# A change to a kernel

A Trainium2 kernel in raw Bass. Each change is traced through the code before it is run; then its result is given, and at the end why.

## The inputs

From the reference program:

~~~python
D_MODEL = 1024
BATCH = 1
SEQ = 1024
DEPTH = 2
HEAD_DIM = 64
ROPE_THETA = 10000.0
RMS_EPS = 1e-6
MIX_HALF = D_MODEL // 2
A_HEADS = MIX_HALF // HEAD_DIM
A_KV_HEADS = 2
IDX_HEADS = 8
IDX_DIM = 64
DSA_TOPK = 256
Q_BLOCK = 128
B_HEAD_DIM = 128
B_HEADS = MIX_HALF // B_HEAD_DIM
B_CHUNK = 64
C_WIDTH = MIX_HALF
C_BLOCKS = 8
C_BLOCK_W = C_WIDTH // C_BLOCKS
CONV_WIDTH = 4
RG_C = 8.0
D_HEADS = MIX_HALF // HEAD_DIM
D_KV_HEADS = 2
WINDOW = 128
MLP_HIDDEN = 4 * D_MODEL
N_EVEN = (DEPTH + 1) // 2
N_ODD = DEPTH // 2
EVEN_SPLITS = (A_HEADS * HEAD_DIM, A_KV_HEADS * HEAD_DIM, A_KV_HEADS * HEAD_DIM,
               IDX_HEADS * IDX_DIM, IDX_DIM, IDX_HEADS,
               MIX_HALF, MIX_HALF, MIX_HALF, MIX_HALF)
ODD_SPLITS = (C_WIDTH, C_WIDTH, D_HEADS * HEAD_DIM, D_KV_HEADS * HEAD_DIM, D_KV_HEADS * HEAD_DIM)
kernel_name = 'hybrid_dsa_hgrn2_rglru_swa_trunk'
~~~

The reference program's inputs, by name, type and shape:

~~~text
x: float32 [1, 1024, 1024]
positions: int32 [1, 1024]
norm_mix_g: float32 [2, 1024]
norm_mlp_g: float32 [2, 1024]
even_w_in: float32 [1, 1024, 3400]
even_w_out: float32 [1, 1024, 1024]
a_q_norm_g: float32 [1, 64]
a_k_norm_g: float32 [1, 64]
b_lb_logits: float32 [2, 512]
b_out_norm_g: float32 [1, 128]
odd_w_in: float32 [1, 1024, 1792]
odd_w_out: float32 [1, 1024, 1024]
c_conv_w: float32 [1, 4, 512]
c_conv_b: float32 [1, 512]
c_rgate_w: float32 [1, 8, 64, 64]
c_rgate_b: float32 [1, 512]
c_igate_w: float32 [1, 8, 64, 64]
c_igate_b: float32 [1, 512]
c_lambda: float32 [1, 512]
d_q_norm_g: float32 [1, 64]
d_k_norm_g: float32 [1, 64]
d_sinks: float32 [1, 8]
mlp_w_up: float32 [2, 1024, 4096]
mlp_w_down: float32 [2, 4096, 1024]
~~~

## The kernel

This version passes the check below. Parts that the changes do not touch are left out, as marked.

~~~python
from contextlib import ExitStack
import math
import numpy as np
import concourse.bass as bass
from concourse import mybir
ALU = mybir.AluOpType
ACT = mybir.ActivationFunctionType
AX_X = mybir.AxisListType.X
F32 = mybir.dt.float32
F32R = mybir.dt.float32r
BF16 = mybir.dt.bfloat16
F16 = mybir.dt.float16
# ... lines 13 to 16 left out
P = 128
S = 1024
D = 1024
T = S // P
KC = D // P
HT = S // 2
HID = 4 * D
HD = 64
# ... lines 25 to 27 left out
BIG = 1e30
MLP_GROUP = 4
MLP_ITERS = HID // P // MLP_GROUP
S_UNITS, S_SUMS, S_ITERS = 4 + 7, 4 * 7, MLP_ITERS - 1
# ... lines 32 to 36 left out
R_GMIX, R_GMLP, R_CONVB, R_RB, R_IB, R_LAM, R_CONVW, R_LB, R_GB, R_AQ, R_AK, R_DQ, R_DK = (
    0, 16, 32, 36, 40, 44, 48, 64, 72, 73, 74, 75, 76)
N_ROWS = 77
# ... lines 40 to 49 left out
    def link(self, instruction):
        self.wait(self.mark(instruction))
def build(nc, a, inv_freq, out):
    with ExitStack() as ctx:
        base = (nc.sbuf_base + 31) // 32 * 32
        KB = 1024
        def at(name, off, shape, dt=F32):
            return nc.alloc_sbuf_tensor_at(name, shape, dt, offset=base + off)
        def sem(name):
            return ctx.enter_context(nc.semaphore(name))
        R_H, R_WH, R_WL, R_RAW, R_X, R_U, R_C = 0, 64 * KB, 96 * KB, 128 * KB, 136 * KB, 168 * KB, 200 * KB
        M1, M2 = R_WH + 16 * KB, R_WL + 16 * KB
        h_hi = at("h_hi", R_H, [P, KC, S], F32R)
        h_lo = at("h_lo", R_H + 32 * KB, [P, KC, S], F32R)
        w_hi = at("w_hi", R_WH, [P, 8, 1024], F32R)
        w_lo = at("w_lo", R_WL, [P, 8, 1024], F32R)
        w_raw = at("w_raw", R_RAW, [P, 2, 1024])
        x = at("x_res", R_X, [P, T, D])
        u_hi = at("u_hi", R_U, [P, MLP_GROUP, S], F32R)
        u_lo = at("u_lo", R_U + 16 * KB, [P, MLP_GROUP, S], F32R)
# ... lines 70 to 84 left out
        ident, head_ones, rot = const("ident", 128), const("head_ones", 128), const("rot", 128)
        lmask = at("lmask", co[0], [P, 7, P], I8)
        cbias = const("cbias", 256)
        cT = const("cT", N_ROWS)
# ... lines 89 to 92 left out
        lb, oml = const("lb", 4), const("oml", 4)
# ... lines 94 to 96 left out
        mx, es = const("mx", 32), const("es", 24)
# ... lines 98 to 105 left out
        SCOFF = [0, 128]
        for q in range(2, T + 1):
            SCOFF.append(SCOFF[-1] + q * P)
        score = at("score", R_X, [P, SCOFF[T]])
# ... lines 110 to 119 left out
        tkc, tkb, cnt, kth, sfl, thr, need, keep = (
# ... lines 121 to 132 stand in the diff
        t2 = at("t2", M2 + 8 * KB, [P, 2, HT])
# ... lines 134 to 143 left out
        QS0 = at("QS0", R_H + 24 * KB, [P, 2, 2, 512], F32R)
        PH0 = at("PH0", R_H + 48 * KB, [P, 3, 512], F32R)
        PF0, PL0 = ([at(f"{n}0_{i}", R_H + (54 + 2 * i) * KB, [P, 512], dt) for i in range(3)]
# ... lines 147 to 162 stand in the diff
        klT = at("klT", R_U + 12 * KB, [P, 512])
        St = at("St", R_U + 14 * KB, [P, 512])
        ek = at("ek", R_C, [P, 512])
        qe = at("qe", R_C + 2 * KB, [P, 512])
# ... lines 167 to 188 left out
        ps = ctx.enter_context(nc.psum_tensor("ps", [P, 8, 512], F32))
        signs = at("signs", R_X, [P, 1024], I8)
        scr_v = nc.dram_tensor("scr_v", (P, T, 512), F32, kind="Internal").ap()
        scr_g = nc.dram_tensor("scr_g", (P, 4, S), F32, kind="Internal").ap()
# ... lines 193 to 214 left out
        U_OUT0 = len(MIX0)
# ... lines 216 to 221 left out
        def slot_of(n):
            if n < U_OUT0:
                return n % 4
            if n < U_MLP0:
                return n - U_OUT0
            if n < U_MIX1:
                return LAST_SLOTS[n - U_MIX1] if n >= U_MIX1 - 8 else None
            if n < U_OUT1:
                return (n - U_MIX1) % 4
            if n < U_MLP1:
                return (n - U_OUT1) % 4
            return LAST_SLOTS[n - U_ALL] if n >= U_ALL - 8 else None
# ... lines 234 to 260 left out
        w_hi_ready, w_ready = sem("w_hi_ready"), sem("w_ready")
        x_landed = [sem(f"x_landed{t}") for t in range(T)]
        own_act, own_dve, own_pool = sem("own_act"), sem("own_dve"), sem("own_pool")
# ... lines 264 to 276 stand in the diff
        iq_moved = [sem("iq_moved0"), sem("iq_moved1")]
        sg_saved = [sem("sg_saved0"), sem("sg_saved1")]
        att = {n: sem(n) for n in (
            "k_hi", "k_lo", "v_hi", "v_lo", "blanks", "q_turned", "q_scaled", "q_hi", "q_lo",
            "mx_done", "mx_read", "m_ready", "diag_ready", "st_done", "p_hi", "p_lo", "pv_done",
            "o_copied", "o_norm", "o_hi", "o_lo")}
        sink_arg, sink_exp, x_saved = (sem(n) for n in ("sink_arg", "sink_exp", "x_saved"))
        z_turned, z_inverted, z_spread = (sem(n) for n in ("z_turned", "z_inverted", "z_spread"))
        rq_spread, forget_ready = sem("rq_spread"), sem("forget_ready")
        q_copied = [[sem(f"q_copied{l}_{i}") for i in range(n)] for l, n in enumerate((2, 3))]
        hg = {n: sem("hg_" + n) for n in (
            "diff", "exp", "prod", "att", "att_read", "kl_arg", "kl_exp", "kl", "kl_turned", "klT", "qe_exp", "qe",
            "last_exp", "o", "o_sq", "o_ss", "o_sd", "o_norm", "o_turned", "o_full", "o_hi", "o_lo", "s_done",
            "s_ready")}
        chunk_moved = [sem(f"chunk_moved{i}") for i in range(4)]
# ... lines 292 to 298 stand in the diff
        HG_SLOTS = 7 * T + R_LOW + 1
# ... lines 300 to 305 stand in the diff
            return t.rearrange("p (h c) -> p h c", h=4)
        H_MIX0 = 0
# ... lines 308 to 314 stand in the diff
        ROPE1 = [(k, j, hf) for k, j, _ in MIX1 if k in ("dq", "dk") for hf in range(2)]
        def rope_index(layer, kind, j, hf):
            return ROPE0.index((kind, j, hf)) if layer == 0 else len(ROPE0) + ROPE1.index((kind, j, hf))
        def sq_index(layer, kind, j, hf):
            order = [r for r in (ROPE0, ROPE1)[layer] if r[0] in ("aq", "ak", "dq", "dk")]
            return 10 * layer + order.index((kind, j, hf))
        def unit_used(n):
# ... lines 322 to 328 stand in the diff
            if n < U_OUT1:
# ... lines 330 to 369 left out
        OC_FIRST, OC_SUMS, OC_TILES = 8, 16, (4, 5, 6, 7, 0, 1, 2, 3)
# ... lines 371 to 406 left out
        def block_outputs(layer, q, g=None):
# ... lines 408 to 517 left out
        def _(pool):
# ... lines 519 to 526 left out
            def split_high(n, extra=None):
                pool.wait_ge(raw_landed[n % 2], landed[n])
                for used in last_uses(n):
                    pool.wait_ge(*used)
                if extra is not None:
                    pool.wait_ge(*extra)
                k = slot_of(n)
                g.tensor_scalar(w_hi[:, k, :], w_raw[:, n % 2, :], 1.0, None, ALU.mult).then_inc(w_hi_ready, 1)
            def split_low(n):
                k = slot_of(n)
                pool.wait_ge(w_hi_ready, n + 1)
                g.tensor_tensor(w_lo[:, k, :], w_raw[:, n % 2, :], w_hi[:, k, :].bitcast(F32),
                                ALU.subtract).then_inc(w_ready, 1)
# ... lines 540 to 597 left out
            def spread_scales(layer, q):
# ... lines 599 to 603 left out
                g.tensor_scalar(rqb[layer][:, q % 2, :].rearrange("p (h c) -> p h c", c=HD),
                                rq[:, 8 * q:8 * q + 8].unsqueeze(2).to_broadcast((P, 8, HD)),
                                1.0, None, ALU.mult).then_inc(rq_spread, 1)
# ... lines 607 to 616 stand in the diff
# ... lines 617 to 624 left out
            def attention(layer, PF, PH, PL, diag):
                Z = EARLIER[layer]
                def diagonal(u):
# ... lines 628 to 633 left out
# ... lines 634 to 642 stand in the diff
# ... lines 643 to 648 left out
                    if u is not None and u % 2:
                        q = u // 2
                        dst = block_outputs(layer, q)
                        pool.wait_ge(att["o_hi"], Z["o_hi"] + q + 1)
                        g.tensor_tensor(h_lo[dst], o_den[dst], h_hi[dst].bitcast(F32), ALU.subtract) \
                            .then_inc(att["o_lo"], 1)
# ... lines 655 to 697 stand in the diff
# ... lines 698 to 708 left out
            pool.wait_ge(v_turned, N_VALUES)
            attention(1, PF1, PH1, PL1, diag1)
            split_mlp(1)
# ... lines 712 to 719 stand in the diff
        def _(act):
            own = Count(act, own_act)
            s = nc.scalar
            def norm(phase):
                def high(t):
                    for b in range(2):
# ... lines 726 to 738 stand in the diff
                    act.wait_ge(*x_ready(phase, t))
                    own.link(s.activation(h_lo[:, :, t * P:(t + 1) * P], x[:, t, :].rearrange("p (k c) -> p k c", k=KC),
# ... lines 741 to 963 left out
            def round_weights(n):
                if n in (4, U_MIX1 + 4):
                    act.wait_ge(w_ready, n)
                act.wait_ge(raw_landed[n % 2], landed[n])
                for used in last_uses(n):
                    act.wait_ge(*used)
                s.activation(w_hi[:, slot_of(n), :], w_raw[:, n % 2, :], ACT.Copy).then_inc(w_hi_ready, 1)
# ... lines 971 to 1017 left out
            for kind, j, _ in MIX0[11:]:
# ... lines 1019 to 1022 left out
                for hf in range(2):
# ... lines 1024 to 1026 left out
                    if kind == "bi":
# ... lines 1028 to 1032 left out
                        s.activation(tmpB[:, 1, :], ps[:, 5, :], ACT.Copy).then_inc(v_ready, 1)
                        nv += 1
                        nb += 1
                        act.wait_ge(v_ready, nv)
# ... lines 1037 to 1045 stand in the diff
                        if j >= 1:
                            act.wait_ge(sg_saved[hf], 16 * j)
                        s.activation(tmpB[:, hf, :], src, ACT.Silu).then_inc(proj_free, 1)
# ... lines 1049 to 1057 left out
            act.wait_ge(proj_free, H_MLP0)
            attention(0, qT, QS0, kT, KS0, va, VH0, PF0, PH0)
# ... lines 1060 to 1071 stand in the diff
                    tk, B = slice(c * P, (c + 1) * P), 1 << l
                    e = cl[:, n % RING, :].rearrange("p (b j) -> p b j", j=2 * B)
# ... lines 1074 to 1076 left out
                    if l == L_KL_EXP:
                        act.wait_ge(hg["kl_arg"], c + 1)
                        s.activation(ek[:], ek[:], ACT.Exp, scale=-1.0).then_inc(hg["kl_exp"], 1)
# ... lines 1080 to 1090 stand in the diff
                            act.wait_ge(hg["s_done"], c)
                        s.activation(klT[:], ps[:, 4, :], ACT.Copy).then_inc(hg["klT"], 1)
# ... lines 1093 to 1102 left out
                        .then_inc(hg["o_sd"], 1)
# ... lines 1104 to 1113 stand in the diff
            act.wait_ge(down_done, G_OUT1)
# ... lines 1115 to 1175 left out
        def _(dve):
# ... lines 1177 to 1190 left out
            def norm_low(phase, t):
                for b in range(2):
                    dve.wait_ge(n_hi, 16 * phase + 2 * t + b + 1)
# ... lines 1194 to 1221 stand in the diff
            dve.wait_ge(gain_landed, 16)
# ... lines 1223 to 1386 left out
            for n in range(LEVELS):
# ... lines 1388 to 1415 left out
                else:
                    link(v.tensor_scalar(need[:, lg], tkc[:, lg], -1.0, -0.5, ALU.mult, ALU.add))
                    for q in LONG:
# ... lines 1419 to 1421 left out
                        part = slice(SCOFF[q], SCOFF[q] + (q + 1) * P)
                        link(v.scalar_tensor_tensor(out=low_keys[q][:], in0=halves(score[:, part], I16, 1), scalar=need[:, i:i + 1],
# ... lines 1424 to 1432 stand in the diff
            link(v.tensor_tensor(thr[:, 0:NB], tkb[:, 0:NB], sfl[:, 0:NB], ALU.mult))
            v.memset(need[:], 0.0).then_inc(thr_ready, 1)
            dve.wait_ge(thr_ready, 1)
            def choose_keys(q, part):
# ... lines 1437 to 1449 left out
                if part == 3:
                    link(v.scalar_tensor_tensor(out=blk, in0=blk, scalar=thr[:, i:i + 1], in1=eq,
# ... lines 1452 to 1458 stand in the diff
                    dve.wait_ge(att["q_hi"], Z["q_hi"] + 2 * q + 2)
# ... lines 1460 to 1575 left out
            attention(0, qT, QS0, QL0, kT, KS0, va, VH0, VL0, identb0, nearb0)
            dve.wait_ge(b_ready, 8)
# ... lines 1578 to 1599 stand in the diff
                    dve.wait_ge(hg["last_exp"], d + 1)
                    dve.wait_ge(hg["o"], d + 1)
                    for h in range(4):
                        hs = slice(h * P, (h + 1) * P)
# ... lines 1604 to 1613 left out
                    v.tensor_reduce(ss[:, 0:4], heads(ps[:, 7, :]), AX_X, ALU.add).then_inc(hg["o_ss"], 1)
                d = after_chunk(n, R_NORM)
# ... lines 1616 to 1636 stand in the diff
                    if l == 0:
# ... lines 1638 to 1643 left out
                        if c == 0:
                            dve.wait_ge(masks_ready, 7)
                    i = 8 * c + l + 1
                    dve.wait_ge(hg["att"], i + 1)
# ... lines 1648 to 1654 stand in the diff
                    dve.wait_ge(u_hi_ready, 7 * i + (u0 + (2, 1, 3)[k]))
                    o = S_OPERAND[k]
                    v.tensor_tensor(uo_lo[o][:], source, uo_hi[o][:].bitcast(F32), ALU.subtract).then_inc(u_ready, 1)
# ... lines 1658 to 1756 left out
            add_and_norm(3, G_OUT1 + 16)
            mlp_by_halves(1)
# ... lines 1759 to 1765 stand in the diff
            def turn(phase, t):
                bufs = XN[phase]
                buf = bufs[t % len(bufs)]
                pe.wait_ge(n_xn, 8 * phase + t + 1)
                for b in range(2):
# ... lines 1771 to 1777 stand in the diff
                (ah, al), (bh, bl) = lhs, rhs
                t_.matmul(out_, ah, bh, start=first, stop=False)
                t_.matmul(out_, ah, bl, start=False, stop=False)
                return t_.matmul(out_, al, bh, start=False, stop=last)
            def project(p, slot, hf, between=None):
                for k in range(KC):
                    if between is not None:
                        between(k)
                    ws, hs = slice(k * P, (k + 1) * P), slice(hf * HT, (hf + 1) * HT)
# ... lines 1787 to 1789 left out
            def project_unit_half(p, n, hf, between=None):
                if hf == 0:
                    pe.wait_ge(w_ready, n + 1)
# ... lines 1793 to 1814 stand in the diff
                pe.wait_ge(w_ready, n0 + 8)
                pe.wait_ge(x_added, g0)
                pe.wait_ge(att["o_copied"], 4 * T)
                for t in range(T + 2):
                    if t < T:
# ... lines 1820 to 1826 stand in the diff
                h0, g0, n0, u0, _, _ = mlp_base(layer)
                with pe.Fori(0, S_ITERS) as i:
# ... lines 1829 to 1853 left out
            def down_last(layer, turns=None):
                _, g0, n0, u0, _, _ = mlp_base(layer)
                g1, n1, u1 = g0 + S_SUMS * S_ITERS, n0 + S_UNITS * S_ITERS, u0 + 7 * S_ITERS
                pe.wait_ge(w_ready, n1 + 8)
                pe.wait_ge(u_ready, u1 + 7)
# ... lines 1859 to 1865 stand in the diff
                r = rope_index(layer, kind, j, hf)
                pe.wait_ge(proj_free, p + 1)
# ... lines 1868 to 2071 left out
            for n in range(HG_SLOTS):
                c, l = divmod(n, 7)
                if c < T:
                    tk = slice(c * P, (c + 1) * P)
                    for i in ([8 * c] if l == 0 else []) + [8 * c + l + 1]:
# ... lines 2077 to 2094 stand in the diff
                        ins.then_inc(hg["kl_turned"], 1)
                d = after_chunk(n, R_OUT)
                if d is not None:
                    pe.wait_ge(hg["att_read"], 8 * (d + 1))
                    pe.wait_ge(hg["qe"], d + 1)
# ... lines 2100 to 2127 stand in the diff
            pe.wait_ge(proj_free, H_MIX1)
# ... lines 2129 to 2191 left out
~~~

## The check

Each version is built for the chip and then run in the instruction-level simulator with its race detector on. The run must end, and the outputs must be finite and agree with the reference within bounds. A version can fail by a data race, a semaphore race, a deadlock, NaN or inf, wrong values, a read of memory that it has not written, or a refusal by the build. The simulator fills memory that was never written with NaN and refuses most reads of bytes that still belong to an earlier tile.

## Change 1, to the kernel above

~~~diff
--- before.py
+++ after.py
@@ -121,12 +121,13 @@
             small(n, 8, I32 if n == "keep" else F32) for n in ("tkc", "tkb", "cnt", "kth", "sfl", "thr", "need", "keep"))
         qT = at("qT", R_U, [P, 4, S])
         iqT = at("iqT", R_U + 16 * KB, [P, 4, S])
-        kf = at("kf", R_U + 16 * KB, [P, 4, S])
+        kf, qf = at("kf", M1, [P, T, 512]), at("qf", M2, [P, T, 512])
+        KQ = (M2 - M1) // 4
+        kq = at("kq", M1, [P, 2 * (KQ + HD)])
         cosT = at("cosT", M1, [P, S])
         sinT = at("sinT", M1 + 4 * KB, [P, S])
         rl = at("rl", M1 + 8 * KB, [P, 2, HT])
-        bT = at("bT", M1, [P, 4, S])
-        qf = at("qf", M2, [P, 4, S])
+        bT = at("bT", R_U + 16 * KB, [P, 4, S])
         vtmp = at("vtmp", M2 + 12 * KB, [P, HT])
         xg = at("xg", M2, [P, 2, HT])
         sq = at("sq", M2 + 4 * KB, [P, 2, HT])
@@ -147,16 +148,12 @@
                     for n, dt in (("PF", F32), ("PL", F32R)))
         o_sum, o_den = at("o_sum", R_H, [P, KC, S]), at("o_den", R_H + 32 * KB, [P, KC, S])
         QL0 = at("QL0", R_U, [P, 4, S], F32R)
-        rqb = [at("rqb0", M1 + 12 * KB, [P, 2, 512]), at("rqb1", R_X + 28 * KB, [P, 2, 512])]
+        rqb = [at("rqb0", R_U + 16 * KB, [P, 2, 512]), at("rqb1", R_X + 28 * KB, [P, 2, 512])]
         VH0, VL0 = (at(n, R_X + o * KB, [P, T, 3, HD], F32R) for n, o in (("VH0", 18), ("VL0", 24)))
         diag0 = at("diag0", R_H + 60 * KB, [P, 3, 512], BF16)
         identb0 = at("identb0", R_X + 30 * KB, [P, P + 2], BF16)
         nearb0 = at("nearb0", R_X, [P, 2 * P], BF16)
         chosen = {q: at(f"chosen{q}", R_X + 4 * SCOFF[q - 1], [P, (q + 1) * P], BF16) for q in range(2, T)}
-        vB = at("vB", R_X, [P, T, 512])
-        sbg = at("sbg", R_X + 16 * KB, [P, 4, S])
-        qh = at("qh", R_H + 16 * KB, [P, 4, S])
-        bh = at("bh", R_H + 48 * KB, [P, 4, S])
         RING = 4
         cl = at("cl", R_U, [P, RING, 512])
         acc = at("acc", R_U + 8 * KB, [P, 2, 512])
@@ -264,13 +261,13 @@
         (const_landed, cs_saved, cs_landed, consts_built, tables_arg, tables_ready, ct_turned, ct_ready, small_arg,
          small_exp, n_sd, n_xn, n_turned, n_hi, n_lo, proj_done, proj_free, down_done, x_added, u_hi_ready, u_squared, u_ready,
          rot_done, rot_read, rope_done, sq_used, sdq_ready, sdk_ready, rq_ready, iw_turned, iw_ready, ik_copied,
-         v_turned, v_ready, sc_done, sc_read, sc_added, thr_ready, level_ready, level_counted, signs_back, gain_landed, vb_saved, lf_ready, b_ready, vb_landed, sg_landed, keys_chosen,
+         v_turned, v_ready, sc_done, sc_read, sc_added, thr_ready, level_ready, level_counted, signs_back, gain_landed, vb_saved, lf_ready, b_ready, keys_chosen,
          masks_ready, gw_zero, gw_landed, conv_done, gate_done, gate_read, a_ready, frac_ready, root_ready, oc_ready,
          oc_hi, oc_lo, out_saved) = (sem(n) for n in (
              "const_landed cs_saved cs_landed consts_built tables_arg tables_ready ct_turned ct_ready small_arg "
              "small_exp n_sd n_xn n_turned n_hi n_lo proj_done proj_free down_done x_added u_hi_ready u_squared u_ready "
              "rot_done rot_read rope_done sq_used sdq_ready sdk_ready rq_ready iw_turned iw_ready ik_copied "
-             "v_turned v_ready sc_done sc_read sc_added thr_ready level_ready level_counted signs_back gain_landed vb_saved lf_ready b_ready vb_landed sg_landed keys_chosen "
+             "v_turned v_ready sc_done sc_read sc_added thr_ready level_ready level_counted signs_back gain_landed vb_saved lf_ready b_ready keys_chosen "
              "masks_ready gw_zero gw_landed conv_done gate_done gate_read a_ready frac_ready root_ready oc_ready "
              "oc_hi oc_lo out_saved").split())
         ik_hi, ik_lo, iq_hi, iq_lo = (sem(n) for n in ("ik_hi", "ik_lo", "iq_hi", "iq_lo"))
@@ -292,7 +289,7 @@
         block = ctx.enter_context(nc.Block())
         N_CONST_DMAS = 16
         N_VALUES = 2 * (1 + 4 + 1)
-        L_KL_ARG, L_KL_EXP, L_KL_PROD, L_KL_TURN, L_KL_COPY = 0, 2, 3, 3, 6
+        L_KL_ARG, L_KL_EXP, L_KL_PROD, L_KL_TURN, L_KL_COPY = 0, 2, 3, 4, 6
         L_QE_EXP, L_QE_PROD, L_LAST, L_SPLIT = 4, 5, 6, 6
         R_OUT, R_SQUARE, R_STATE, R_ROOT, R_NORM, R_TURN, R_GATE, R_HIGH, R_LOW = 1, 4, 5, 6, 7, 6, 9, 10, 11
         READ_LAG = 3
@@ -300,6 +297,16 @@
         def after_chunk(n, r):
             c, rem = divmod(n - r - 7, 7)
             return c if rem == 0 and 0 <= c < T else None
+        def chunk_values(t, c):
+            return t[:, 4:8, c * P:(c + 1) * P]
+        def of_chunk(t, c):
+            return t[:, c, :].rearrange("p (h c) -> p h c", h=4)
+        def by_chunks(t, j, hf):
+            return t[:, 4 * hf:4 * hf + 4, j * P:(j + 1) * P]
+        def in_chunks(ap):
+            return ap.rearrange("p (c t) -> p c t", c=4)
+        OA_SLOTS = [7 * c + l for c in range(2, T) for l in (0, 2)] + [7 * T + l for l in (0, 2, 4, 5)]
+        OA_LAG = 3
         def chunk_landed(c):
             return chunk_moved[min(c, 2) + c // 4], 32 * (1, 1, 2, 4)[min(c, 2) + c // 4]
         def heads(t):
@@ -308,7 +315,7 @@
         H_MLP0 = 2 * len(MIX0)
         H_MIX1 = H_MLP0 + 2 * MLP_GROUP * MLP_ITERS
         H_MLP1 = H_MIX1 + 2 * len(MIX1)
-        G_OUT0, G_MLP0 = 0, 16
+        G_OUT0, G_MLP0 = 0, 32
         G_OUT1 = G_MLP0 + MLP_SUMS
         G_MLP1 = G_OUT1 + 32
         ROPE0 = [(k, j, hf) for k, j, _ in MIX0 if k in ("iq", "ik", "aq", "ak") for hf in range(2)]
@@ -322,7 +329,7 @@
             if n < U_OUT0:
                 return proj_done, 2 * n + 2
             if n < U_MLP0:
-                return down_done, G_OUT0 + 16
+                return down_done, G_OUT0 + (16 if n < U_OUT0 + 4 else 32)
             if n < U_MIX1:
                 j = n - (U_MIX1 - 8)
                 return (proj_done, H_MLP0 + 8 * S_ITERS + 2 * j + 2) if j < 4 else (down_done, G_OUT1)
@@ -607,10 +614,11 @@
             def forget(j, hf):
                 tk = slice(hf * HT, (hf + 1) * HT)
                 pool.wait_ge(proj_free, 2 * (15 + j) + hf + 1)
-                if j == 3 and hf == 0:
+                if j == 0 and hf == 0:
                     pool.wait_ge(att["q_turned"], T)
-                own.link(g.tensor_scalar(bT[:, j, tk], kf[:, j, tk], oml[:, j:j + 1], lb[:, j:j + 1], ALU.mult, ALU.add))
-                g.tensor_scalar(kf[:, j, tk], bT[:, j, tk], -1.0, 1.0, ALU.mult, ALU.add).then_inc(forget_ready, 1)
+                k, f = by_chunks(kf, j, hf), in_chunks(bT[:, j, tk])
+                own.link(g.tensor_scalar(f, k, oml[:, j:j + 1], lb[:, j:j + 1], ALU.mult, ALU.add))
+                g.tensor_scalar(k, f, -1.0, 1.0, ALU.mult, ALU.add).then_inc(forget_ready, 1)
             for n in range(U_OUT0 + 4):
                 if 4 <= n < U_OUT0:
                     split_low(n)
@@ -634,9 +642,23 @@
                     for h in range(4):
                         ins = g.tensor_scalar(diag[:, u % 3, h * P:(h + 1) * P], ident[:], m[:, h:h + 1], None, ALU.mult)
                     ins.then_inc(att["diag_ready"], 1)
+                def level_mask(l):
+                    if l == 0:
+                        pool.wait_ge(att["mx_read"], 1)
+                    B = 1 << l
+                    v = lmask[:, l, :].rearrange("p (b j) -> p b j", j=2 * B)
+                    own.link(g.memset(lmask[:, l, :], 1.0))
+                    own.link(g.memset(v[:, :, 0:B], 0.0))
+                    own.link(g.affine_select(out=v, in_=v, compare_op=ALU.is_ge, fill=0.0, base=B - 1,
+                                             pattern=[[2 * B, P // (2 * B)], [0, 2 * B]], channel_multiplier=-1))
+                    g.affine_select(out=v, in_=v, compare_op=ALU.is_ge, fill=0.0, base=0,
+                                    pattern=[[-2 * B, P // (2 * B)], [0, 2 * B]],
+                                    channel_multiplier=1).then_inc(masks_ready, 1)
                 for u in range(2):
                     diagonal(u)
                 for n in range(STEPS[layer]):
+                    if layer == 0 and n % 4 == 2 and n // 4 < 7:
+                        level_mask(n // 4)
                     if n < len(TILES[layer]):
                         pool.wait_ge(att["p_hi"], Z["p_hi"] + n + 1)
                         g.tensor_tensor(PL[n % 3][:], PF[n % 3][:], PH[:, n % 3, :].bitcast(F32), ALU.subtract) \
@@ -655,43 +677,23 @@
                     if layer == 1 and oc_unit(n) is not None:
                         split_low(oc_unit(n))
             attention(0, PF0, PH0, PL0, diag0)
-            pool.wait_ge(keys_chosen, T - 2)
-            for l in range(7):
-                B = 1 << l
-                v = lmask[:, l, :].rearrange("p (b j) -> p b j", j=2 * B)
-                own.link(g.memset(lmask[:, l, :], 1.0))
-                own.link(g.memset(v[:, :, 0:B], 0.0))
-                own.link(g.affine_select(out=v, in_=v, compare_op=ALU.is_ge, fill=0.0, base=B - 1,
-                                         pattern=[[2 * B, P // (2 * B)], [0, 2 * B]], channel_multiplier=-1))
-                g.affine_select(out=v, in_=v, compare_op=ALU.is_ge, fill=0.0, base=0,
-                                pattern=[[-2 * B, P // (2 * B)], [0, 2 * B]],
-                                channel_multiplier=1).then_inc(masks_ready, 1)
             for n in range(7 * T):
                 c, l = divmod(n, 7)
                 tk, B = slice(c * P, (c + 1) * P), 1 << l
-                e = cl[:, n % RING, :].rearrange("p (h b j) -> p h b j", h=4, j=2 * B)
-                keys = kf[:, :, tk].rearrange("p h (b j) -> p h b j", j=2 * B)
-                queries = qh[:, :, tk].rearrange("p h (b j) -> p h b j", j=2 * B)
+                e = cl[:, n % RING, :].rearrange("p (m s j) -> p m s j", s=2, j=B)
+                pairs = kq[:, 0:2 * (KQ + B)].rearrange("p (s r) -> p s r", s=2)[:, :, c * 512:(c + 1) * 512]
+                mixed = pairs.rearrange("p s (m j) -> p m s j", j=2 * B)[:, :, :, 0:B]
                 pool.wait_ge(hg["exp"], 2 * n + 2)
-                g.tensor_tensor(e[:, :, :, 0:B], e[:, :, :, 0:B], keys[:, :, :, 0:B], ALU.mult) \
-                    .then_inc(hg["prod"], 1)
-                g.tensor_tensor(e[:, :, :, B:2 * B], e[:, :, :, B:2 * B], queries[:, :, :, B:2 * B], ALU.mult) \
-                    .then_inc(hg["prod"], 1)
+                g.tensor_tensor(e, e, mixed, ALU.mult).then_inc(hg["prod"], 1)
                 if l == L_KL_PROD:
                     pool.wait_ge(hg["kl_exp"], c + 1)
-                    g.tensor_tensor(heads(ek[:]), heads(ek[:]), kf[:, :, tk], ALU.mult).then_inc(hg["kl"], 1)
+                    g.tensor_tensor(ek[:], ek[:], kf[:, c, :], ALU.mult).then_inc(hg["kl"], 1)
                 if l == L_QE_PROD:
                     pool.wait_ge(hg["qe_exp"], c + 1)
-                    g.tensor_tensor(heads(qe[:]), heads(qe[:]), qh[:, :, tk], ALU.mult).then_inc(hg["qe"], 1)
-                if l == L_SPLIT:
-                    unit = U_OUT0 + 4 + c // 2
-                    if c == 0:
-                        for c_ in range(T):
-                            pool.wait_ge(*chunk_landed(c_))
-                    if c % 2 == 0:
-                        split_high(unit)
-                    else:
-                        split_low(unit)
+                    g.tensor_tensor(qe[:], qe[:], qf[:, c, :], ALU.mult).then_inc(hg["qe"], 1)
+                if l == L_SPLIT and c >= 2 and c % 2:
+                    split_low(U_OUT0 + 4 + c // 2 - 1)
+            split_low(U_OUT0 + 7)
             pool.wait_ge(hg["att_read"], 8 * T)
             window_and_causal_masks().then_inc(consts_built, 1)
             split_mlp(0)
@@ -712,8 +714,12 @@
         def x_ready(phase, t):
             if phase == 0:
                 return x_landed[t], 16
-            g0 = {1: G_OUT0, 2: G_MLP0 + S_SUMS * S_ITERS, 3: G_OUT1 + 16}[phase]
+            g0 = {1: G_OUT0 + 16, 2: G_MLP0 + S_SUMS * S_ITERS, 3: G_OUT1 + 16}[phase]
             return x_added, g0 + 2 * t + 2
+        def first_bank(phase):
+            return 0 if phase == 1 else 4
+        def turned_bank(phase, t, b):
+            return 4 - first_bank(phase) + (2 * t + b) % 4
         GAIN = [R_GMIX, R_GMLP, R_GMIX + 8, R_GMLP + 8]
         XN = [[xn, xn2], [xn, xn2], [xn], [xn, xn2]]
         @block.scalar
@@ -726,13 +732,13 @@
                         act.wait_ge(n_turned, phase * 16 + 2 * t + b + 1)
                         if phase == 0:
                             s.activation(h_hi[:, 4 * b:4 * b + 4, t * P:(t + 1) * P],
-                                         ps[:, (2 * t + b) % 4, :].rearrange("p (k c) -> p k c", k=4), ACT.Copy) \
+                                         ps[:, turned_bank(phase, t, b), :].rearrange("p (k c) -> p k c", k=4), ACT.Copy) \
                                 .then_inc(n_hi, 1)
                             continue
                         for k in range(4):
                             kc = 4 * b + k
                             ins = s.activation(h_hi[:, kc, t * P:(t + 1) * P],
-                                               ps[:, (2 * t + b) % 4, k * P:(k + 1) * P], ACT.Identity,
+                                               ps[:, turned_bank(phase, t, b), k * P:(k + 1) * P], ACT.Identity,
                                                scale=cT[:, GAIN[phase] + kc:GAIN[phase] + kc + 1])
                         ins.then_inc(n_hi, 1)
                 for t in range(T):
@@ -1037,9 +1043,9 @@
                         act.dma_start(scr_v[:, 4 * hf:4 * hf + 4, j * P:(j + 1) * P],
                                       tmpB[:, 1, :].rearrange("p (t c) -> p t c", t=4)).then_inc(vb_saved, 16)
                     if kind == "bq":
-                        s.activation(qf[:, j, tk], src, ACT.Silu).then_inc(proj_free, 1)
+                        s.activation(by_chunks(qf, j, hf), in_chunks(src), ACT.Silu).then_inc(proj_free, 1)
                     if kind == "bf":
-                        s.activation(kf[:, j, tk], src, ACT.Sigmoid).then_inc(proj_free, 1)
+                        s.activation(by_chunks(kf, j, hf), in_chunks(src), ACT.Sigmoid).then_inc(proj_free, 1)
                     if kind == "bg":
                         if j == 0 and hf == 0:
                             act.wait_ge(vb_saved, 16 * nb)
@@ -1060,12 +1066,17 @@
             act.wait_ge(att["o_lo"], T)
             act.wait_ge(b_ready, 8)
             for c in range(T):
-                tk = slice(c * P, (c + 1) * P)
-                act.dma_start(bh[:, :, tk], bT[:, :, tk]).then_inc(chunk_landed(c)[0], 16)
-                act.dma_start(qh[:, :, tk], qf[:, :, tk]).then_inc(chunk_landed(c)[0], 16)
-                if c == 1:
-                    act.dma_start(vB[:], scr_v).then_inc(vb_landed, 16)
-                    act.dma_start(sbg[:], scr_g).then_inc(sg_landed, 16)
+                act.dma_start(chunk_values(o_sum, c), heads(scr_v[:, c, :])).then_inc(chunk_landed(c)[0], 16)
+                act.dma_start(chunk_values(o_den, c), scr_g[:, :, c * P:(c + 1) * P]).then_inc(chunk_landed(c)[0], 16)
+            for t in range(T):
+                act.dma_start(x[:, t, :], a["x"][0, t * P:(t + 1) * P, :]).then_inc(x_landed[t], 16)
+            def round_last(i):
+                c = 2 * i + 1
+                act.wait_ge(hg["prod"], 7 * c + 7)
+                act.wait_ge(hg["kl"], c + 1)
+                act.wait_ge(hg["qe"], c + 1)
+                act.wait_ge(hg["att"], 8 * c + 1)
+                round_weights(U_OUT0 + 4 + i)
             for n in range(HG_SLOTS):
                 c, l = divmod(n, 7)
                 if c < T:
@@ -1080,11 +1091,11 @@
                     if l == L_QE_EXP:
                         if c:
                             act.wait_ge(hg["o"], c)
-                        s.activation(heads(qe[:]), bh[:, :, tk], ACT.Exp).then_inc(hg["qe_exp"], 1)
+                        s.activation(heads(qe[:]), bT[:, :, tk], ACT.Exp).then_inc(hg["qe_exp"], 1)
                     if l == L_LAST:
                         if c:
                             act.wait_ge(hg["s_ready"], c)
-                        s.activation(es[:, 0:4], bh[:, :, c * P + P - 1], ACT.Exp).then_inc(hg["last_exp"], 1)
+                        s.activation(es[:, 0:4], bT[:, :, c * P + P - 1], ACT.Exp).then_inc(hg["last_exp"], 1)
                     if l == L_KL_COPY:
                         act.wait_ge(hg["kl_turned"], c + 1)
                         if c:
@@ -1104,10 +1115,9 @@
                 d = after_chunk(n, R_HIGH)
                 if d is not None:
                     act.wait_ge(hg["o_full"], d + 1)
-                    s.activation(h_hi[:, 4:8, d * P:(d + 1) * P], heads(vB[:, d, :]), ACT.Copy).then_inc(hg["o_hi"], 1)
-            act.wait_ge(hg["o_lo"], T)
-            for t in range(T):
-                act.dma_start(x[:, t, :], a["x"][0, t * P:(t + 1) * P, :]).then_inc(x_landed[t], 16)
+                    s.activation(h_hi[:, 4:8, d * P:(d + 1) * P], chunk_values(o_den, d), ACT.Copy).then_inc(hg["o_hi"], 1)
+                if l == L_SPLIT and c >= 2 and c % 2 == 0:
+                    round_last(c // 2 - 1 if c < T else 3)
             norm(1)
             mlp(0)
             norm(2)
@@ -1194,28 +1204,26 @@
                     if phase == 0:
                         dst = slice(t * P, (t + 1) * P)
                         v.tensor_tensor(h_lo[:, 4 * b:4 * b + 4, dst],
-                                        ps[:, (2 * t + b) % 4, :].rearrange("p (k c) -> p k c", k=4),
+                                        ps[:, turned_bank(phase, t, b), :].rearrange("p (k c) -> p k c", k=4),
                                         h_hi[:, 4 * b:4 * b + 4, dst].bitcast(F32), ALU.subtract).then_inc(n_lo, 1)
                         continue
                     for k in range(4):
                         kc = 4 * b + k
                         dst = slice(t * P, (t + 1) * P)
                         ins = v.scalar_tensor_tensor(
-                            out=h_lo[:, kc, dst], in0=ps[:, (2 * t + b) % 4, k * P:(k + 1) * P],
+                            out=h_lo[:, kc, dst], in0=ps[:, turned_bank(phase, t, b), k * P:(k + 1) * P],
                             scalar=cT[:, GAIN[phase] + kc:GAIN[phase] + kc + 1],
                             in1=h_hi[:, kc, dst].bitcast(F32), op0=ALU.mult, op1=ALU.subtract)
                     ins.then_inc(n_lo, 1)
-            def add_bank(g, i, t, hf, first_x=None):
-                dve.wait_ge(down_done, i + (g + 1))
-                if first_x is not None:
-                    dve.wait_ge(*first_x)
+            def add_bank(g, t, hf, bank0=4):
+                dve.wait_ge(down_done, g + 1)
                 dst = x[:, t, hf * HT:(hf + 1) * HT]
-                v.tensor_tensor(dst, ps[:, 4 + g % 4, :], dst, ALU.add).then_inc(x_added, 1)
-            def add_and_norm(phase, g0, first_x=False):
+                v.tensor_tensor(dst, ps[:, bank0 + g % 4, :], dst, ALU.add).then_inc(x_added, 1)
+            def add_and_norm(phase, g0):
                 for t in range(T + 1):
                     if t < T:
                         for hf in range(2):
-                            add_bank(g0 + 2 * t + hf, 0, t, hf, (x_landed[t], 32) if first_x else None)
+                            add_bank(g0 + 2 * t + hf, t, hf, first_bank(phase))
                         norm_tile(phase, t)
                     if t >= 1:
                         norm_low(phase, t - 1)
@@ -1424,9 +1432,6 @@
                                                     in1=halves(score[:, part], U16, 0), op0=ALU.is_equal, op1=ALU.mult))
                     v.memset(tkc[:, lg], 0.5 - 2.0 ** (LOW_BITS - 1)).then_inc(level_ready, 1)
                     dve.wait_ge(level_ready, n + 2)
-            link(v.tensor_copy(score[:, 0:P], cbias[:, P:2 * P]))
-            link(v.memset(score[:, P:2 * P], 0.0))
-            link(v.tensor_copy(score[:, 2 * P:3 * P], cbias[:, P:2 * P]))
             link(v.tensor_copy(halves(tkb[:, lg], I16, 1), need[:, lg]))
             link(v.tensor_scalar(halves(tkb[:, lg], U16, 0), tkc[:, lg], -1.0, 0.5, ALU.mult, ALU.add))
             own.wait(taken_short)
@@ -1452,7 +1457,7 @@
                                                 op0=ALU.is_gt, op1=ALU.add))
                     link(v.tensor_scalar(chosen[q][:], blk, BIG, -BIG, ALU.mult, ALU.add))
                     diag = chosen[q][:, q * P:(q + 1) * P]
-                    v.tensor_tensor(diag, diag, cbias[:, P:2 * P], ALU.add).then_inc(keys_chosen, 1)
+                    v.tensor_tensor(diag, diag, nearb0[:, P:2 * P], ALU.add).then_inc(keys_chosen, 1)
             def attention(layer, Q, QS, QL, K, KS, V, VH, VL, identb, nearb):
                 Z, NQ, N = EARLIER[layer], N_QUERY_BUFS[layer], len(TILES[layer])
                 def query_low(q):
@@ -1578,22 +1583,26 @@
             dve.wait_ge(att["o_lo"], T)
             for n in range(HG_SLOTS):
                 c, l = divmod(n, 7)
+                if n - OA_LAG in OA_SLOTS:
+                    i = OA_SLOTS.index(n - OA_LAG)
+                    dve.wait_ge(x_landed[i // 2], 32)
+                    dve.wait_ge(down_done, G_OUT0 + i + 1)
+                    part = x[:, i // 2, i % 2 * HT:(i % 2 + 1) * HT]
+                    v.tensor_tensor(part, ps[:, 4, :], part, ALU.add).then_inc(x_added, 1)
                 if c < T:
                     tk, B = slice(c * P, (c + 1) * P), 1 << l
                     if n >= RING:
                         cc, ll = divmod(n - RING, 7)
                         dve.wait_ge(hg["att"], 8 * cc + ll + 2)
-                    if l == 0:
-                        dve.wait_ge(*chunk_landed(c))
-                    bb = bh[:, :, tk].rearrange("p h (b j) -> p h b j", j=2 * B)
+                    bb = bT[:, :, tk].rearrange("p h (b j) -> p h b j", j=2 * B)
                     ref = bb[:, :, :, B - 1:B].to_broadcast((P, 4, P // (2 * B), 2 * B))
                     v.tensor_tensor(cl[:, n % RING, :].rearrange("p (h b j) -> p h b j", h=4, j=2 * B), bb, ref,
                                     ALU.subtract).then_inc(hg["diff"], 1)
                     if l == L_KL_ARG:
                         if c:
                             dve.wait_ge(hg["kl_turned"], c)
-                        last = bh[:, :, c * P + P - 1:c * P + P].to_broadcast((P, 4, P))
-                        v.tensor_tensor(heads(ek[:]), bh[:, :, tk], last, ALU.subtract).then_inc(hg["kl_arg"], 1)
+                        last = bT[:, :, c * P + P - 1:c * P + P].to_broadcast((P, 4, P))
+                        v.tensor_tensor(heads(ek[:]), bT[:, :, tk], last, ALU.subtract).then_inc(hg["kl_arg"], 1)
                 d = after_chunk(n, R_STATE)
                 if d is not None:
                     dve.wait_ge(hg["s_done"], d + 1)
@@ -1616,21 +1625,21 @@
                 if d is not None:
                     dve.wait_ge(hg["o_sd"], d + 1)
                     link(v.reciprocal(rstd[:, 0:4], sd[:, 0:4]))
-                    v.tensor_tensor(heads(vB[:, d, :]), heads(ps[:, 5, :]),
+                    v.tensor_tensor(chunk_values(o_sum, d), heads(ps[:, 5, :]),
                                     rstd[:, 0:4].unsqueeze(2).to_broadcast((P, 4, P)), ALU.mult) \
                         .then_inc(hg["o_norm"], 1)
                 d = after_chunk(n, R_GATE)
                 if d is not None:
                     dve.wait_ge(hg["o_turned"], d + 1)
-                    dve.wait_ge(sg_landed, 16)
-                    v.scalar_tensor_tensor(out=heads(vB[:, d, :]), in0=heads(ps[:, 7, :]), scalar=cT[:, R_GB:R_GB + 1],
-                                           in1=sbg[:, :, d * P:(d + 1) * P], op0=ALU.mult, op1=ALU.mult) \
+                    dve.wait_ge(*chunk_landed(d))
+                    v.scalar_tensor_tensor(out=chunk_values(o_den, d), in0=heads(ps[:, 7, :]), scalar=cT[:, R_GB:R_GB + 1],
+                                           in1=chunk_values(o_den, d), op0=ALU.mult, op1=ALU.mult) \
                         .then_inc(hg["o_full"], 1)
                 d = after_chunk(n, R_LOW)
                 if d is not None:
                     dk = slice(d * P, (d + 1) * P)
                     dve.wait_ge(hg["o_hi"], d + 1)
-                    v.tensor_tensor(h_lo[:, 4:8, dk], heads(vB[:, d, :]), h_hi[:, 4:8, dk].bitcast(F32), ALU.subtract) \
+                    v.tensor_tensor(h_lo[:, 4:8, dk], chunk_values(o_den, d), h_hi[:, 4:8, dk].bitcast(F32), ALU.subtract) \
                         .then_inc(hg["o_lo"], 1)
                 c, l = divmod(n - READ_LAG, 7)
                 if 0 <= c < T:
@@ -1648,7 +1657,7 @@
                     dve.wait_ge(hg["att_read"], i)
                     v.copy_predicated(heads(acc[:, c % 2, :]), lmask[:, l, :].unsqueeze(1).to_broadcast((P, 4, P)),
                                       heads(ps[:, i % 4, :])).then_inc(hg["att_read"], 1)
-            add_and_norm(1, G_OUT0, first_x=True)
+            add_and_norm(1, G_OUT0 + 16)
             def mlp_by_halves(layer):
                 h0, g0, n0, u0, q0, _ = mlp_base(layer)
                 def low(i, k, source):
@@ -1759,7 +1768,7 @@
             mlp_last(1)
             for t in range(T):
                 for hf in range(2):
-                    add_bank(G_MLP1 + S_SUMS * S_ITERS + 2 * t + hf, 0, t, hf)
+                    add_bank(G_MLP1 + S_SUMS * S_ITERS + 2 * t + hf, t, hf)
         @block.tensor
         def _(pe):
             t_ = nc.tensor
@@ -1771,7 +1780,7 @@
                     if t >= 2:
                         pe.wait_ge(n_lo, 16 * phase + 2 * (t - 2) + b + 1)
                     for k in range(4):
-                        ins = t_.transpose(ps[:, (2 * t + b) % 4, k * P:(k + 1) * P],
+                        ins = t_.transpose(ps[:, turned_bank(phase, t, b), k * P:(k + 1) * P],
                                            buf[:, (4 * b + k) * P:(4 * b + k + 1) * P], ident[:])
                     ins.then_inc(n_turned, 1)
             def products(out_, lhs, rhs, first, last):
@@ -1793,22 +1802,28 @@
                 if p >= 4:
                     pe.wait_ge(proj_free, p - 3)
                 project(p, slot_of(n), hf, between)
-            def down(src, slots, g, i16, t, w_last=None, k0=0):
+            def down(src, slots, g, t, w_last=None, k0=0, bank0=4):
                 for hf in range(2):
                     if g + hf >= 4:
-                        pe.wait_ge(x_added, i16 + (g + hf - 3))
+                        pe.wait_ge(x_added, g + hf - 3)
                     ts_, cs = slice(t * P, (t + 1) * P), slice(hf * HT, (hf + 1) * HT)
                     for k, slot in enumerate(slots):
                         if w_last is not None and k == len(slots) - 1:
                             pe.wait_ge(w_ready, w_last)
-                        ins = products(ps[:, 4 + (g + hf) % 4, :], (src[0][:, k0 + k, ts_], src[1][:, k0 + k, ts_]),
+                        ins = products(ps[:, bank0 + (g + hf) % 4, :], (src[0][:, k0 + k, ts_], src[1][:, k0 + k, ts_]),
                                        (w_hi[:, slot, cs], w_lo[:, slot, cs]), k == 0, k == len(slots) - 1)
                     ins.then_inc(down_done, 1)
-            def out_projection(phase, n0, g0):
+            def out_projection_of_recurrence(phase, n0, g0):
                 pe.wait_ge(w_ready, n0 + 7)
+                pe.wait_ge(hg["att_read"], 8 * T)
                 for t in range(T + 2):
                     if t < T:
-                        down((h_hi, h_lo), list(range(8)), g0 + 2 * t, 0, t, n0 + 8 if t == 0 else None)
+                        pe.wait_ge(hg["o_lo"], t + 1)
+                        down((h_hi, h_lo), list(range(4, 8)), g0 + 2 * t, t, n0 + 8 if t == 0 else None, k0=4,
+                             bank0=first_bank(phase))
+                    if t == 2:
+                        pe.wait_ge(x_added, g0)
+                        pe.wait_ge(hg["o_full"], T)
                     if t >= 2:
                         turn(phase, t - 2)
             def out_projection_of_attention(phase, n0, g0):
@@ -1820,7 +1835,7 @@
                         pe.wait_ge(att["o_lo"], T + t + 1)
                         if t == 1:
                             pe.wait_ge(att["o_norm"], 2 * T)
-                        down((h_hi, h_lo), list(range(4)), g0 + 2 * t, 0, t, k0=4)
+                        down((h_hi, h_lo), list(range(4)), g0 + 2 * t, t, k0=4)
                     if t >= 2:
                         turn(phase, t - 2)
             def mlp_by_halves(layer):
@@ -1859,7 +1874,7 @@
                 for t in range(T):
                     if t == T // 2:
                         pe.wait_ge(u_ready, u1 + 8)
-                    down((u_hi, u_lo), [slot_of(n1 + 4 + j) for j in range(4)], g1 + 2 * t, 0, t)
+                    down((u_hi, u_lo), [slot_of(n1 + 4 + j) for j in range(4)], g1 + 2 * t, t)
                     if turns is not None and t >= 2:
                         turn(turns, t - 2)
             def rope_products(layer, kind, j, hf, p):
@@ -2077,18 +2092,21 @@
                         if i >= 4:
                             pe.wait_ge(hg["att_read"], i - 3)
                         if i % 8:
-                            pe.wait_ge(hg["prod"], 2 * n + 2)
+                            pe.wait_ge(hg["prod"], n + 1)
                         else:
-                            pe.wait_ge(*chunk_landed(c))
+                            pe.wait_ge(forget_ready, 8)
                         for h in range(4):
                             hs = slice(h * P, (h + 1) * P)
-                            keys, queries = (cl[:, n % RING, hs],) * 2 if i % 8 else (kf[:, h, tk], qh[:, h, tk])
+                            keys, queries = (cl[:, n % RING, hs],) * 2 if i % 8 else (kf[:, c, hs], qf[:, c, hs])
                             ins = t_.matmul(ps[:, i % 4, hs], keys, queries, start=True, stop=True)
                         ins.then_inc(hg["att"], 1)
                     if l == L_KL_TURN:
                         pe.wait_ge(hg["kl"], c + 1)
                         if c:
                             pe.wait_ge(hg["klT"], c)
+                        added = sum(m < n for m in OA_SLOTS)
+                        if added:
+                            pe.wait_ge(x_added, G_OUT0 + added)
                         for h in range(4):
                             hs = slice(h * P, (h + 1) * P)
                             ins = t_.transpose(ps[:, 4, hs], ek[:, hs], ident[:])
@@ -2100,28 +2118,37 @@
                     if d:
                         pe.wait_ge(hg["s_ready"], d)
                         pe.wait_ge(hg["o_norm"], d)
-                    else:
-                        pe.wait_ge(vb_landed, 16)
+                    pe.wait_ge(*chunk_landed(d))
                     for h in range(4):
                         hs = slice(h * P, (h + 1) * P)
-                        ins = t_.matmul(ps[:, 5, hs], acc[:, d % 2, hs], vB[:, d, hs], start=True, stop=(d == 0))
+                        ins = t_.matmul(ps[:, 5, hs], acc[:, d % 2, hs], chunk_values(o_sum, d)[:, h, :], start=True, stop=(d == 0))
                         if d:
                             ins = t_.matmul(ps[:, 5, hs], qe[:, hs], St[:, hs], start=False, stop=True)
                     ins.then_inc(hg["o"], 1)
                     pe.wait_ge(hg["klT"], d + 1)
                     for h in range(4):
                         hs = slice(h * P, (h + 1) * P)
-                        ins = t_.matmul(ps[:, 6, hs], klT[:, hs], vB[:, d, hs], start=True, stop=True)
+                        ins = t_.matmul(ps[:, 6, hs], klT[:, hs], chunk_values(o_sum, d)[:, h, :], start=True, stop=True)
                     ins.then_inc(hg["s_done"], 1)
                 d = after_chunk(n, R_TURN)
                 if d is not None:
                     pe.wait_ge(hg["o_norm"], d + 1)
                     for h in range(4):
                         hs = slice(h * P, (h + 1) * P)
-                        ins = t_.transpose(ps[:, 7, hs], vB[:, d, hs], ident[:])
+                        ins = t_.transpose(ps[:, 7, hs], chunk_values(o_sum, d)[:, h, :], ident[:])
                     ins.then_inc(hg["o_turned"], 1)
-            pe.wait_ge(hg["o_lo"], T)
-            out_projection(1, U_OUT0, G_OUT0)
+                if n in OA_SLOTS:
+                    i = OA_SLOTS.index(n)
+                    ts_, cs = slice(i // 2 * P, (i // 2 + 1) * P), slice(i % 2 * HT, (i % 2 + 1) * HT)
+                    if i == 0:
+                        pe.wait_ge(w_ready, U_OUT0 + 4)
+                    pe.wait_ge(x_added, G_OUT0 + i)
+                    pe.wait_ge(hg["klT"], min(c, T))
+                    for k in range(4):
+                        ins = products(ps[:, 4, :], (h_hi[:, k, ts_], h_lo[:, k, ts_]), (w_hi[:, k, cs], w_lo[:, k, cs]),
+                                       k == 0, k == 3)
+                    ins.then_inc(down_done, 1)
+            out_projection_of_recurrence(1, U_OUT0, G_OUT0 + 16)
             pe.wait_ge(n_lo, 32)
             mlp_by_halves(0)
             up_last(0)
~~~

### Trace

1. Hunks in order.
- Buffers: `kf` moves to M1 and `qf` (M2) takes layout `[P, T, 512]`; `kq` spans both; `bT` and `rqb0` go to R_U+16 KB; `vB`, `sbg`, `qh`, `bh` go.
- Semaphores `vb_landed`, `sg_landed` go. `L_KL_TURN` becomes 4. New helpers, `OA_SLOTS`, `OA_LAG`. `G_MLP0` becomes 32, and `unit_used` 16 or 32.
- Pool: `forget` relaid; level masks move into `attention(0)`; one product per level; `split_low` only.
- ACT: bank helpers, `by_chunks` writes, V and gate DMAs into `o_sum`/`o_den`, early x loads, `round_last`.
- DVE: `add_bank` signature, score copies removed, `nearb0` in place of `cbias`, bank-4 adds, in-place gate.
- PE: turned banks, `down` banks, bank-4 products, split output projection.

2. `kq` addressing. M1 = 80 KB, M2 = 112 KB, so KQ = 8192 floats. The view `kq[:, 0:2*(KQ+B)]` with s=2 has stride KQ+B. For s=0 it reads kf at c*512+2Bm+j, and for s=1 qf at c*512+B+2Bm+j. For c=7 the last query element is KQ+7*512+512-2B+B+B-1 = KQ+4095, the last of qf. The declared tail crosses `w_raw`, but no access reaches it. The access has three free dimensions, and `e` as `(m s j)` puts keys first and queries second in each 2B run. Since 512 and 128 are multiples of 2B, heads never mix. Correct.

3. `forget`. For j=1, hf=1: `by_chunks` gives `kf[:, 4:8, 128:256]`, shape P,4,128; `in_chunks(bT[:, 1, 512:1024])` has the same shape. The Silu and Sigmoid writes match. PE reads `kf[:, c, hs]`, which is head h, chunk c. `rqb0` is 4 KB at R_U+16 KB, exactly `bT[:, 0]`; the `q_turned` wait moved from j==3 to j==0, matching the move from M1+12 KB.

4. Does the new layout overwrite old scratch too soon? The first bq half now covers M2..M2+8 KB (`xg`, `sq`), the second `t2` and `vtmp`. The first bf half covers `cosT` and `sinT`, the second `rl`. `rqb0` lies on `iqT`. The last readers and ACT waits before these writes are in omitted lines. Where PE turns the queries is omitted too. This cannot be closed or made a finding; it is residual race or deadlock risk.

5. Masks. `lmask` is at `co[0]`, immediately before `const("cbias", 256)`: probably the same bytes. It needs 896 of 1024. The removed wait on `keys_chosen` protected cbias reads; `choose_keys` now reads `nearb0[:, P:2*P]`, 256 bytes of the 512 at R_X, below `chosen2` at byte 512. `level_mask(0)` waits `mx_read` 1. Construction of `nearb0` and its source are in omitted lines, so whether it used the deleted score copies is not shown. Masks are written at steps 2,6,...,26, seven in all, and DVE still waits `masks_ready` 7. cbias is rebuilt after `att_read` 64.

6. DMA destinations. `chunk_values(o_sum, c)` is R_H+16..32 KB and `o_den` R_H+48..64 KB, the areas `qh` and `bh` used, after the same `o_lo` and `b_ready` waits. Two DMAs per chunk give 32, 32, 64 and 128, as `chunk_landed` says; only full totals are waited for, as the Trainium skill (DMA page) requires. x loads overwrite R_X after attention ended; `x_landed` becomes 32.

7. In-place reuse for chunk d. PE reads V at slot 8+7d. DVE waits `s_done` at 12+7d and writes `o_norm` over V at 14+7d. PE turns it, DVE gates `o_den` after `o_turned` and `chunk_landed(d)`, ACT writes `h_hi` after `o_full`, and DVE writes `h_lo` over `o_den` after `o_hi`. The subtraction has identical input and output addresses, elementwise. Every reader precedes its overwriter.

8. Bank 4. `OA_SLOTS` = 14,16,21,23,...,49,51,56,58,60,61: sixteen. Slot 14 waits `klT` 2, so the ACT reads of chunks 0 and 1 ended. Slot 16 waits `x_added` 1, from DVE slot 17. DVE slot 16 needs `att` of slot 13 and `o_turned` 1 from PE slot 13, so no cycle. Slot 18's transpose waits `x_added` 2, from DVE slot 19; DVE slot 18 needs `att` 19 (PE slot 15) and `o_hi` 1 (ACT slot 17). Slot 21 waits `klT` 3, given at ACT slot 20.
- Tail: slot 58 waits 13 (DVE 59), slot 60 waits 14 (DVE 61), slot 61 waits 15 (DVE 63). The slot-63 add stands before the norm, and PE slot 62 waits for that norm afterwards. DVE slot 64 adds the last. No deadlock, and no two engines meet in bank 4; the Trainium skill (PSUM page) makes such a meeting an error.

9. Weights. w_hi slot 4+i is 4 KB at M1+4i KB, kf chunks 2i and 2i+1. `round_last(0)` at ACT slot 20 has c=1: waits `prod` 14, `kl` 2, `qe` 2, `att` 9. Product counts are now one per level, 7c+7, and PE waits n+1. `round_last(3)` comes at slot 62, inside 68 slots. Pool splits at slots 27, 41, 55 and after the loop; each waits `w_hi_ready` n+1, so its w_lo write over qf follows the PE reads. Pool and ACT increments stay ordered.

10. Output projection. PE waits `att_read` 64, then uses banks 0..3 with g=16..31. Turns use 4..7: before t=2 come `x_added` 16 for bank 4 and `o_full` 8 for banks 5 to 7, since that DVE instruction follows its reads of banks 5 and 6. Down at t=4 waits `x_added` 21; DVE first needs turn 0 for `norm_low(0)`, already issued at t=2. `n_lo` 32 frees all banks before the MLP. Slots 0..3 are released at `down_done` 16, slots 4..7 at 32; g offsets stay multiples of 4. Phases 0, 2 and 3 keep turned banks 0..3.

11. bT is now read directly. DVE waits `b_ready` 8, as does ACT before its Exp reads; klT and St end at R_U+16 KB, where bT starts. `tk` is set in the ACT loop before `bT[:, :, tk]`. No missing producer.

12. Every count that the printed lines show closes. The riskiest printed access is the bank-4 product between transposes; `pe.wait_ge(hg["klT"], min(c, T))` and the `added` wait close it. What remains open is the earlier overwriting of scratch in step 4 and the unseen construction of `nearb0`. The forecast is a pass, with a data race as the chief alternative.

Verdict before the run: it passes the check (chance of passing: 66 in 100).

### Result

The version read memory that it had not written, or went out of bounds.

~~~text
RuntimeError: Attempt to read data for sbuf tensor kq_118 (id: 75) accessed memory that's potentially conflicting with
  - kf_116 (line 57, 
~~~

## Trying a fix

The message refuses a read through `kq_118` because bytes of it still belong to `kf_116`, made by the `return` of `at` on line 57; the list is cut after that name. The change allocates `kf`, `qf` and `kq` as three tensors over the same memory. ACT writes sigmoid results and Pool's `forget` writes keys through `kf`, and ACT writes queries through `qf`. Nothing ever writes through `kq`, yet Pool reads `mixed`, a view of `kq`, in every product. Addresses and order can be right and the read is still refused. The new `kq = at(...)` set this off. A repair can let producers and all readers share one tensor: `kf` and `qf` as views of `kq`, at element 0 and element KQ = 8192. That keeps the one product per level and mends the `qf` half too.

~~~diff
--- before.py
+++ after.py
@@ -122,7 +122,8 @@
         qT = at("qT", R_U, [P, 4, S])
         iqT = at("iqT", R_U + 16 * KB, [P, 4, S])
-        kf, qf = at("kf", M1, [P, T, 512]), at("qf", M2, [P, T, 512])
         KQ = (M2 - M1) // 4
         kq = at("kq", M1, [P, 2 * (KQ + HD)])
+        kf = kq[:, 0:T * 512].rearrange("p (c t) -> p c t", c=T)
+        qf = kq[:, KQ:KQ + T * 512].rearrange("p (c t) -> p c t", c=T)
         cosT = at("cosT", M1, [P, S])
         sinT = at("sinT", M1 + 4 * KB, [P, S])
~~~

Every write of keys and queries now goes through `kq`, so the strided product reads bytes of its own tensor. The addresses, shapes and semaphore counts stay as they were. The declared tail over `w_raw` and `x` is still never touched, and the `w_lo` slots between the halves are stepped over. The main risk is a fault hidden so far: a race on the scratch under `kf` and `qf`, whose last readers are not printed, or a slip late in the bank-4 schedule. Chance of passing: 72 in 100.

The patched version passed the check.

The run confirms that the check accepts the keys and queries once `kf` and `qf` are views of `kq`; the patched version was not run on a chip. The patch only quiets the check: the instructions, addresses and waits stay the same, so the program does the same work as before it. Nothing of the change is given up. The try's "in every product" is too wide: `ek` is multiplied by `kf[:, c, :]` and `qe` by `qf[:, c, :]`.

## Why change 1 failed

The rule that decides the case is stated with the check: most reads are refused when their bytes still belong to an earlier tile. Equal addresses do not transfer that ownership; a write under the name that is read does.

Before the change the products read `keys` from `kf` and `queries` from `qh`. `kf` was written under its own name, and `qh` was filled by `act.dma_start(qh[:, :, tk], qf[:, :, tk])`, so each read used the name of its writer.

By the code, the addresses and values are those intended, and the tensor declarations are not instructions.

On a chip. Only the checker objects to this; by the code and the pages no harm to the result on a chip follows (not run).

The trace in hindsight. Step 2 is where it went wrong. It worked out that s=0 "reads kf at c*512+2Bm+j", called the view "Correct", and stopped at addresses. It never asked under which name those bytes are written. The rule was stated with the check.

Step 11's "No missing producer" looked at `bT`, `klT`, `St` and `tk`, and not at `kq`. Step 12 called the bank-4 product the riskiest printed access, but the access that the check refused is the printed read through `kq`.

The doubt in step 4 and the unseen construction of `nearb0` in step 5 were left as risks, with a data race as the chief alternative. The message reported neither, and the patched version passed with both unchanged.

To carry over. When a change adds a second `at(...)` tensor over existing bytes so that one access can span two buffers, check that the bytes were written under that same tensor. Matching addresses do not satisfy this simulator, while views cut from one tensor do.
